# A change to a kernel

A Trainium2 kernel in raw Bass. Each change is traced through the code before it is run; then its result is given, and at the end why.

## The inputs

From the reference program:

~~~python
D_MODEL = 1024
BATCH = 1
SEQ = 256
DEPTH = 2
HEAD_DIM = 64
GROUP_W = D_MODEL // 4
MIX_W = 4 * GROUP_W
DIFF_HEADS = GROUP_W // HEAD_DIM
DIFF_QK_DIM = HEAD_DIM // 2
CONV_W = GROUP_W
CONV_KERNEL = 31
GMLP_HEADS = GROUP_W // HEAD_DIM
GMLP_W = GROUP_W
CHUNK = 128
FOX_HEADS = GROUP_W // HEAD_DIM
FOX_W = GROUP_W
D_FF = ((8 * D_MODEL // 3 + 127) // 128) * 128
Q_BLOCK = 128
N_MOD = 9
EPS = 1e-6
NEG_INF = -1e30
DIFF_Q0 = 0
DIFF_K0 = DIFF_Q0 + DIFF_HEADS * 2 * DIFF_QK_DIM
DIFF_V0 = DIFF_K0 + DIFF_HEADS * 2 * DIFF_QK_DIM
CONV0 = DIFF_V0 + DIFF_HEADS * HEAD_DIM
GMLP0 = CONV0 + 2 * CONV_W
FOX_Q0 = GMLP0 + 2 * GMLP_W
FOX_K0 = FOX_Q0 + FOX_W
FOX_V0 = FOX_K0 + FOX_W
FOX_F0 = FOX_V0 + FOX_W
IN_COLS = FOX_F0 + FOX_HEADS
DIL_GROUPS = ((128, 1), (512, 4), (2048, 16))
HEADS_PER_DIL_GROUP = 4
N_HEADS_A = HEADS_PER_DIL_GROUP * len(DIL_GROUPS)
N_HEADS_B = 6
N_HEADS_C = 6
N_HEADS = N_HEADS_A + N_HEADS_B + N_HEADS_C
MIX_WIDTH = N_HEADS * HEAD_DIM
def setup_inputs(seed=0):
    out = dict(first_inputs(seed))
    for name, value in second_inputs(seed + 1).items():
        if name != "x":
            out[name + "_2"] = value
    return out
def setup_inputs(seed=0):
    import zlib
    import numpy as np
    out = dict(_drawn_inputs(seed))
    spreads = {}
    factors = {'diff_qk_g': 7.763,
     'diff_out_g': 5.028,
     'conv_b': 7.022,
     'conv_norm_g': 5.49,
     'conv_norm_b': 8.0,
     'gmlp_norm_g': 8.0,
     'gmlp_norm_b': 8.0,
     'gmlp_bs': 3.074,
     'fox_qk_g': 8.0}
    for name, (base, spread) in spreads.items():
        noise = np.random.default_rng([zlib.crc32(name.encode()), seed]).standard_normal(out[name].shape)
        drawn = base * np.exp(spread * noise) if base else spread * noise
        out[name] = jnp.asarray(drawn.astype(out[name].dtype))
    for name, factor in factors.items():
        out[name] = (out[name] * factor).astype(out[name].dtype)
    return out
~~~

## The kernel

This version passes the check below. Parts that the changes do not touch are left out, as marked.

~~~python
from contextlib import ExitStack
import math
import numpy as np
import concourse.bass as bass
from concourse import mybir
F32 = mybir.dt.float32
F32R = mybir.dt.float32r
ALU = mybir.AluOpType
ACT = mybir.ActivationFunctionType
AX = mybir.AxisListType
P = 128
D = 1024
S = 256
L = 2
KT = D // P
# ... lines 16 to 24 left out
RING = 4
SCW = 384
# ... lines 27 to 40 left out
    at, parts = {}, []
    def put(name, a):
        at[name] = sum(p.shape[1] for p in parts)
# ... lines 44 to 63 left out
        for half in (0, 8):
# ... lines 65 to 77 left out
    before = (k < q).astype(np.float32)
    before = np.concatenate([before[:P, :], before[P:, P:]], axis=1)
# ... lines 80 to 96 left out
class Engine:
# ... lines 98 to 113 left out
    def step(self, mark=None, sem=None, by=1):
        s = sem or self.own
        self.count[s.name] = self.count.get(s.name, 0) + by
        if mark:
            self.plan.marks[self.part, mark] = (s.name, self.part, self.count[s.name])
        return by
# ... lines 120 to 124 left out
        return sum(self.old.totals.get((name, q), 0) for q in PARTS[:PARTS.index(part)]) + n
    def at(self, mark=None):
        if mark is None:
            return self._value(self.own.name, self.part, self.count.get(self.own.name, 0))
        if not self.old.marks:
            return 1
        for part in PARTS[PARTS.index(self.part)::-1]:
            if (part, mark) in self.old.marks:
                return self._value(*self.old.marks[part, mark])
        raise KeyError(mark)
# ... lines 135 to 139 left out
    def freed(self, phase, i, before=False):
        return self._chunks(phase, (START[phase] + i) // RING + (1 if before else 2),
                            CHUNKS["one"] // RING, CHUNKS["two"] // RING)
    def arrived(self, phase, i):
        n = START[phase] + i
        y = 2 if phase in TWO else 0
        loads = n // RING + 1 + (y if phase in TWO and n >= START["y"] else 0)
        return 16 * self._chunks(phase, loads, CHUNKS["one"] // RING, CHUNKS["two"] // RING + y)
# ... lines 148 to 152 left out
for _phases in (ONE, TWO):
    _at = 0
    for _name, _n in _phases.items():
        START[_name] = _at
        _at += _n
FF_PARTS = ((0, 6), (6, 6), (12, 5), (17, 5))
# ... lines 159 to 165 stand in the diff
        _at += (ONE if _part == "one" else TWO)[_name]
    SPLIT_CHUNKS[_part] = _at
    assert _at % 2 == 0
ADA_AT = {("f1in", p): 3 + p for p in range(1, 9)}
ADA_AT.update({("f1out", g): 12 + g for g in range(4)})
ADA_AT.update({("f2in", p): 15 + p for p in range(1, 7)})
# ... lines 172 to 180 left out
Z_UNITS = (("ca", (0, 1), 768, False), ("cg", (2, 3), 1024, False), ("dq", (4,), 0, False), ("dk", (5,), 256, False),
# ... lines 182 to 191 left out
Z2_BETWEEN = between_heads()
def slot_of(phase, i):
    return (START[phase] + i) % RING
def split_slot(phase, i):
    return (SPLIT_START[phase] + i) % 2
def k_tiles(phase, i):
    if phase in ("f1out", "f2out"):
# ... lines 199 to 204 left out
def halves(phase, i):
    n = k_tiles(phase, i)[1]
    return (0, (n + 1) // 2), ((n + 1) // 2, n // 2)
# ... lines 208 to 211 left out
        self.name, self.kind, self.maps, self.out_tile, self.half = name, kind, maps, out_tile, half
HEADS_ONE = [Head(f"d{h}", "diff", [(4 * (h // 2) + 2 * (h % 2) + c, h // 2, h // 2, "causal") for c in range(2)],
                  h // 2, h % 2) for h in range(4)]
HEADS_ONE += [Head(f"x{h}", "fox", [(h, h // 2, h // 2, "causal")], h // 2, h % 2) for h in range(4)]
HEADS_TWO = [Head(f"a{j}", "soft", [(4 * g + j, (4 * g + j) // 2, (4 * g + j) // 2, f"window{g}") for g in range(3)],
                  j // 2, j % 2) for j in range(4)]
# ... lines 218 to 221 left out
ARENA = 20480 + 2 * 6 * SCW
def lag(heads, j):
    return 1 if len(heads[j].maps) == 3 else 2
STEPS_AFTER = 3
SLOTS = 6
# ... lines 227 to 229 left out
    last = {}
# ... lines 231 to 233 left out
        if kind in banks:
            kind, i = "bank", banks[kind][i]
        before = last.get((kind, i))
        last[kind, i] = frees
        return i, before
    for u, h in enumerate(heads):
        h.u, h.pair = u, u // 2
# ... lines 241 to 258 left out
def build(nc, dram, out, at, old):
    plan = Plan()
    with ExitStack() as ctx:
# ... lines 262 to 265 left out
        bank = ctx.enter_context(nc.psum_tensor("bank", [P, 8, 512], F32))
        ring = sb("ring", RING, 8, 256)
        w_hi, w_lo = sb("w_hi", 2, 8, 256, dtype=F32R), sb("w_lo", 2, 8, 256, dtype=F32R)
        h = sb("h", KT, S)
        hn, hn_lo = sb("hn", KT, S, dtype=F32R), sb("hn_lo", KT, S, dtype=F32R)
# ... lines 271 to 283 left out
        def rounded(name, start, *dims):
            assert start + int(np.prod(dims)) <= ARENA
            return nc.alloc_sbuf_tensor_at(name, [P, *dims], dtype=F32R, offset=arena_at + 4 * start)
        def view(start, *dims):
            n = int(np.prod(dims))
            assert start + n <= ARENA
            v = arena[:, start:start + n]
            names = " ".join(f"d{i}" for i in range(len(dims)))
            if len(dims) == 1:
                return v
            return v.rearrange(f"p ({names}) -> p {names}", **{f"d{i}": d for i, d in enumerate(dims[1:], 1)})
        act_tmp = view(ARENA - 1024, 2, 512)
# ... lines 296 to 305 left out
        tile1, turned1 = view(0, SLOTS, SCW), view(SLOTS * SCW, SLOTS, SCW)
# ... lines 307 to 315 left out
        qd, kd, vd, qf, kf, vf, mix, fa, fb, yp, cv, u_, vg, ft, od, cg, cd, qs, rr = place.values()
        rows = view(8192, L, P)
        rows_cw = view(8192 + 256, L, P)
        rows_ws = view(8192 + 512, L, 4, P)
        rows_n2 = view(8192 + 1536, P)
        rows_c = view(8192 + 1664, P)
        q2 = view(0, 24, S)
# ... lines 323 to 330 stand in the diff
        result, result_rows = view(0, KT, S), view(KT * S, 2, D)
        def tab(name, n=P, off=0):
            return const[:, at[name] + off:at[name] + off + n]
        ident, ones = tab("ident"), tab("ones")
        norm_total, norm_rstd = bank[:, 4, 0:S], bank[:, 4, S:2 * S]
        normed = bank[:, 5:7, 0:S]
        eps = tab("eps", 1)
        tensor_done, scalar_done = sem("tensor_done"), sem("scalar_done")
        vector_done, pool_done = sem("vector_done"), sem("pool_done")
        weights_used = sem("weights_used")
# ... lines 341 to 343 left out
        weights_free = [sem(f"weights_free_{i}") for i in range(RING)]
        weights_in = [sem(f"weights_in_{i}") for i in range(RING)]
# ... lines 346 to 362 left out
        def _(sp):
# ... lines 364 to 461 left out
            for layer in eng.layers("one"):
                ffn("f1", dram["ffn1_w_in"], dram["ffn1_w_out"], layer)
                for _, chunks, col, _ in Z_UNITS:
                    for j, i in enumerate(chunks):
                        nk = 8 // len(chunks)
# ... lines 467 to 470 left out
            for layer in eng.layers("two"):
                for _, chunks, col, _ in Z2_UNITS:
                    for j, i in enumerate(chunks):
                        nk = 8 // len(chunks)
# ... lines 475 to 482 left out
                for i in range(16):
                    k0, nk = DN_PARTS[i % 4]
# ... lines 485 to 491 left out
        def _(pool):
            eng = Engine(pool, pool_done, plan, old)
            def split(phase, i):
                r, q = slot_of(phase, i), split_slot(phase, i)
                for half, done in enumerate((weights_split, weights_free[r])):
                    k0, n = halves(phase, i)[half]
                    ks = slice(half * 4, half * 4 + n)
                    pool.wait_ge(weights_rounded, eng.split_chunk(phase, i) * 2 + half + 1)
# ... lines 500 to 510 stand in the diff
        @block.tensor
        def _(pe):
            eng = Engine(pe, tensor_done, plan, old)
            mm = pe.matmul
            for slot in weights_free:
                pe.sem_inc(slot, 1)
            pe.sem_inc(weights_used, eng.step(None, weights_used, 4))
            def turn(dst, src, mark=None):
                n = src.shape[0]
                i = pe.transpose(dst, src, ident[0:n, 0:n])
                if mark:
                    i.then_inc(tensor_done, eng.step(mark))
            def terms(out, w, w_lo, x, x_lo, token_major, start, stop):
                for i, (a, b) in enumerate(((w, x), (w, x_lo), (w_lo, x))):
                    if token_major:
                        a, b = b, a
                    last = mm(out, a, b, start=start and i == 0, stop=stop and i == 2)
                return last
            def half_ready(phase, i, half):
                if half == 0:
                    pe.wait_ge(weights_split, eng.split_chunk(phase, i) + 1)
                else:
                    pe.wait_ge(weights_free[slot_of(phase, i)], eng.freed(phase, i))
            def product(phase, chunks, outs, token_major=False, free=(), first=None, part=(0, 1)):
# ... lines 535 to 539 left out
                for i in chunks:
                    q = split_slot(phase, i)
                    for half, (k0, n) in enumerate(halves(phase, i)):
# ... lines 543 to 545 left out
                        steps = [(c, k) for k in range(n) for c in range(2)] if first \
                            else [(c, k) for c in range(2) for k in range(n)]
                        for c, k in steps:
                            ws, xs = cols(c)
                            kx, kw = k_tiles(phase, i)[0] + k0 + k, half * 4 + k
# ... lines 551 to 556 left out
            def out_product(phase, chunks, x, outs, done, free, last_x):
                total = sum(k_tiles(phase, i)[1] for i in chunks)
                for i in chunks:
# ... lines 560 to 562 left out
                    for half, (k0, n) in enumerate(halves(phase, i)):
                        half_ready(phase, i, half)
                        for c in range(2):
                            if i == chunks[0] and half == 0:
                                for by, mark in free[c:c + 1]:
                                    pe.wait_ge(by, eng.at(mark))
                            ws = slice(c * P, (c + 1) * P)
                            for k in range(n):
                                kx, kw = k_tiles(phase, i)[0] + k0 + k, half * 4 + k
                                last = terms(outs[c], w_hi[:, q, kw, ws], w_lo[:, q, kw, ws], x[:, kx, 0], x[:, kx, 1],
                                             False, kx == 0, kx == total - 1)
                            if c == 1:
                                last.then_inc(weights_used, eng.step(f"used {phase} {i}" if half else
# ... lines 576 to 598 stand in the diff
                pe.wait_ge(vector_done, eng.at(f"h {n}"))
                mm(norm_total, ones, square[:], start=False, stop=True) \
                    .then_inc(tensor_done, eng.step(f"sum {n}"))
            def ada_reduce(layer, c):
# ... lines 603 to 720 left out
            def attention(heads, q_of, tile, tt, filler):
                for i in range(len(heads) + STEPS_AFTER):
                    if i < len(heads):
                        scores(heads[i], *q_of(heads[i])[:2])
                    filler(i, 0)
                    if i < len(heads) and len(heads[i].maps) == 3:
                        scores(heads[i], *q_of(heads[i])[:2], maps=(2,))
                    filler(i, 1)
                    for j, hd in enumerate(heads):
                        if j + lag(heads, j) == i:
                            turned(hd, *q_of(hd)[:2], tile)
                    for j, hd in enumerate(heads):
                        if j + lag(heads, j) + 1 == i:
                            outputs(hd, q_of(hd)[2], tt,
                                    f"heads {heads[0].name} {hd.pair - 2}" if hd.pair >= 2 else None)
            for layer in eng.layers("one"):
# ... lines 737 to 787 left out
                def between(i, rest):
# ... lines 789 to 792 left out
                    if i == 5:
# ... lines 794 to 796 left out
                        last.then_inc(tensor_done, eng.step("conv mean"))
                    if i == 6:
                        pe.wait_ge(scalar_done, eng.at("conv squares"))
                        for j in range(2):
                            last = mm(bank[:, 1, 0:S], ones, cg[:, j, :], start=(j == 0), stop=(j == 1))
                        last.then_inc(tensor_done, eng.step("conv var"))
                    if i == 8:
                        pe.wait_ge(vector_done, eng.at("conv centred"))
# ... lines 805 to 817 stand in the diff
                norm_sum("z2")
                def freed_by(p):
                    i = Z2_UNITS[p][0]
                    return (vector_done, f"by cos {i}") if i in ROTARY else (scalar_done, f"z2 out {i}")
                def z2_unit(p, part=(0, 1)):
                    _, chunks, _, tm = Z2_UNITS[p]
                    b = (bank[:, p % 4] if p < BEFORE_HEADS else bank[:, p % 2]).rearrange("p (c s) -> p c s", c=2)
                    before = p - (4 if p <= BEFORE_HEADS else 2)
                    product("z2", chunks, (b[:, 0], b[:, 1]), token_major=tm, part=part,
                            free=(freed_by(before),) if before >= 0 and 0 in part else (),
# ... lines 828 to 839 left out
                pe.wait_ge(scalar_done, eng.at("z2 out 14"))
                pe.wait_ge(vector_done, eng.at("unseen in parts"))
                def filler(i, rest):
                    for p, half in Z2_BETWEEN[i][1:] if rest else Z2_BETWEEN[i][:1]:
                        z2_unit(p, (half,))
                    if not rest:
                        return
                    for unit, step in ((15, 5), (16, 9), (5, 11), (11, 11), (17, 13)):
# ... lines 848 to 877 stand in the diff
                    product("up", (i,), (b[:, 0], b[:, 1]), first=None if i else "up",
                            free=((parts_done, f"up split {i - 4}"),) if i >= 4 else ())
                for g in range(4):
                    out_product("dn", tuple(range(4 * g, 4 * g + 4)), up2,
                                (bank[:, 2 * (g % 2), 0:S], bank[:, 2 * (g % 2) + 1, 0:S]), f"dn out {g}",
                                ((vector_done, f"dn squares {2 * g - 4}"), (vector_done, f"dn squares {2 * g - 3}"))
# ... lines 884 to 886 left out
            for t in range(2):
                for k in range(KT):
                    pe.wait_ge(vector_done, eng.at(f"normed k final {k}"))
# ... lines 890 to 894 left out
        def _(act):
# ... lines 896 to 913 left out
            def round_half(phase, i, half):
                r, q = slot_of(phase, i), split_slot(phase, i)
                k0, n = halves(phase, i)[half]
                act.wait_ge(weights_used, eng.split_chunk(phase, i) * 2 + half + 1)
                f(w_hi[:, q, half * 4:half * 4 + n], ring[:, r, k0:k0 + n], ACT.Copy).then_inc(weights_rounded, 1)
            def round_chunk(phase, i):
                act.wait_ge(weights_in[slot_of(phase, i)], eng.arrived(phase, i))
                for half in range(2):
                    round_half(phase, i, half)
# ... lines 923 to 1003 left out
            def copies(hd, tile, tt):
                if hd.kind == "stick":
# ... lines 1006 to 1008 left out
                    f(tt[:, hd.ps[0][0]], bank[:, hd.sb[0][0], 0:SCW], ACT.Exp) \
                        .then_inc(scalar_done, eng.step(f"copied {hd.name} 0"))
                    return
                for m in range(len(hd.pb)):
                    act.wait_ge(tensor_done, eng.at(f"turned {hd.name} {m}"))
                    if hd.ps[m][1]:
# ... lines 1015 to 1021 stand in the diff
                    between(i)
                    for j, hd in enumerate(heads):
# ... lines 1024 to 1029 stand in the diff
            norm_root("f1")
            copy_row(1)
            round_chunk("f1in", 0)
            copy_row(3)
            for layer in eng.layers("one"):
# ... lines 1035 to 1075 left out
                act.wait_ge(weights_used, eng.at("used z 10"))
# ... lines 1077 to 1079 left out
                act.wait_ge(weights_used, eng.at("used z 11"))
                f(vg[:], bank[:, 1].rearrange("p (c s) -> p c s", c=2), ACT.Gelu_apprx_tanh) \
                    .then_inc(scalar_done, eng.step("gate gelu"))
                functions(ln_exp)
                act.wait_ge(vector_done, eng.at("gate stats"))
                f(small[:, 20:22], small[:, 16:20].rearrange("p (c b) -> p c b", c=2)[:, :, 1], ACT.Ln, bias=eps) \
                    .then_inc(scalar_done, eng.step())
# ... lines 1087 to 1093 stand in the diff
                    if i == 6:
                        act.wait_ge(tensor_done, eng.at("conv var"))
                        f(rstd[:], bank[:, 1, 0:S], ACT.Ln, bias=eps, scale=1.0 / 256) \
                            .then_inc(scalar_done, eng.step())
                        act.wait_ge(scalar_done, eng.at())
                        f(rstd[:], rstd[:], ACT.Exp, scale=-0.5).then_inc(scalar_done, eng.step("conv rstd"))
                    if i == 7:
                        act.wait_ge(vector_done, eng.at("heads d0 1"))
                        f(qs[:, 0], od[:].rearrange("p a s -> p (a s)"), ACT.Square) \
                            .then_inc(scalar_done, eng.step("od squares"))
                    if i == 8:
                        group_rstd("od", 0, 0, 64)
                        functions("silu_and_others")
                        act.wait_ge(vector_done, eng.at("conv normed"))
                        for j in range(2):
                            f(mix[:, 2 + j, :], cd[:, j, :], ACT.Silu,
# ... lines 1110 to 1116 stand in the diff
                ffn("f2")
            for layer in eng.layers("two"):
                ahead[0] = 0
                round_to("z2", 1)
                norm("z2")
                def copy_out(p):
                    i, chunks, _, _ = Z2_UNITS[p]
                    act.wait_ge(weights_used, eng.at(f"used z2 {chunks[-1]}"))
# ... lines 1125 to 1136 left out
                    if i == 11:
                        dst = k2[:, 10:12, :]
                    elif i < 18:
                        dst = v2[:, :, 256 * (i - 12):256 * (i - 11)]
                    else:
                        dst = gates[:, 2 * (i - 18):2 * (i - 17), :]
                    f(dst, b, ACT.Copy).then_inc(scalar_done, eng.step(f"z2 out {i}"))
                for p in range(BEFORE_HEADS):
                    round_to("z2", Z2_UNITS[p][1][-1] + 1)
                    copy_out(p)
                round_to("z2", BEFORE_HEADS + 3)
                def between(i):
# ... lines 1149 to 1166 stand in the diff
                for i in range(16):
                    act.wait_ge(weights_used, eng.at(f"used up {i}"))
                    if i >= 2:
                        act.wait_ge(vector_done, eng.at(f"up squared {i - 2}"))
                    f(act_tmp[:, i % 2], bank[:, i % 4], ACT.Relu).then_inc(relu_done, eng.step(f"up relu {i}", relu_done))
# ... lines 1172 to 1175 left out
                    act.wait_ge(vector_done, eng.at(f"up squared {i}"))
                    f(up2[:, 2 * i:2 * i + 2, 0, :], bank[:, i % 4].rearrange("p (c s) -> p c s", c=2), ACT.Copy) \
                        .then_inc(relu_done, eng.step(f"up hi {i}", relu_done))
# ... lines 1179 to 1189 left out
        def _(dve):
            eng = Engine(dve, vector_done, plan, old)
            tt, ts, stt = dve.tensor_tensor, dve.tensor_scalar, dve.scalar_tensor_tensor
# ... lines 1193 to 1362 left out
                            .then_inc(vector_done, eng.step(f"scaled {hd.name}" if m == n - 1 and j else None))
            def pair_out(heads, i, dst):
                hd = heads[i]
                if hd.half == 0:
# ... lines 1367 to 1375 stand in the diff
                    if j:
                        dve.wait_ge(vector_done, eng.at())
                    for i in range(2):
# ... lines 1379 to 1385 left out
                        ins.then_inc(vector_done, eng.step("conv out" if j == CONV_K - 1 and i else None))
                tap[0] += n
            def attention(heads, tile, dst, filler):
                for i in range(len(heads) + STEPS_AFTER):
                    three = i < len(heads) and len(heads[i].maps) == 3
                    if i < len(heads):
                        maxima(heads[i], tile, (0, 1) if three else (0, 1, 2))
                    for j, hd in enumerate(heads):
                        if j + 1 == i:
                            scaling(hd, tile)
                    if three:
                        maxima(heads[i], tile, (2,))
                    for j in range(len(heads)):
                        if j + lag(heads, j) + 1 == i:
                            pair_out(heads, j, dst)
                    filler(i)
            for layer in eng.layers("one"):
# ... lines 1403 to 1495 left out
                for k, op in ((0, ALU.mult), (1, ALU.add)):
                    i = tt(vg[:], vg[:], gain[:, k:k + 1].to_broadcast([P, 2, 256]), op)
                    i.then_inc(vector_done, eng.step("gate normed" if k else None))
                    if not k:
                        dve.wait_ge(vector_done, eng.at())
                for j in range(4):
                    dve.wait_ge(tensor_done, eng.at(f"mixed {j // 2}"))
                    r = slice(64 * (j % 2), 64 * (j % 2) + 64)
                    dst = mix[r, 4 + j // 2, :].rearrange("p (c t) -> p c t", c=2)
                    b = bank[:, j // 2].rearrange("p (a c s) -> p a c s", a=2, c=2)[r, j % 2]
                    bias = par[r, O_BS + (j // 2) * P:O_BS + (j // 2 + 1) * P].rearrange("p (o t) -> p o t", o=1)
                    tt(dst, b, bias.to_broadcast([64, 2, P]), ALU.add).then_inc(vector_done, eng.step())
# ... lines 1508 to 1514 stand in the diff
                            stt(cd[:, j, :], bank[:, 0, 0:S], -1.0 / 256, cv[:, j, :], ALU.mult, ALU.add) \
                                .then_inc(vector_done, eng.step("conv centred" if j else None))
                    if i == 7:
                        dve.wait_ge(scalar_done, eng.at("conv rstd"))
                        for j in range(2):
                            tt(cd[:, j, :], cd[:, j, :], rstd[:], ALU.mult) \
                                .then_inc(vector_done, eng.step("conv normed" if j else None))
                    if i == 9:
                        dve.wait_ge(scalar_done, eng.at("od rstd"))
# ... lines 1524 to 1531 stand in the diff
                        k = 2 * i + c
                        add_last_square("seven f2" if k == KT - 1 else None)
# ... lines 1534 to 1540 stand in the diff
                dve.wait_ge(vector_done, eng.at())
                scale_norm("f2", lambda k: col(der, 16 + k), 48)
                ffn("f2", 64, layer)
            for layer in eng.layers("two"):
                if layer == 0:
                    for dst, src in ((ident_r, "ident"), (unseen, "before_neg")):
                        dve.tensor_copy(dst[:], tab(src)).then_inc(vector_done, eng.step("unseen in parts"))
# ... lines 1548 to 1554 left out
                for n, i in enumerate(ROTARY):
# ... lines 1556 to 1564 left out
                    if i < 6:
                        dst = q2[:, 4 * i:4 * i + 4, :].rearrange("p (t a) s -> p t a s", a=2)
# ... lines 1567 to 1571 left out
                        for m in range(2):
                            ts(dst[:, 0:t, m], rot[:, 0:t], tab("in64_eighth", 1, m), None, ALU.mult) \
                                .then_inc(vector_done, eng.step(f"rotated {i}" if m else None))
                    else:
                        k0 = 2 * (i - 6)
                        if half:
                            dve.tensor_copy(k2[:, k0 + 1, :], src[:, 1]).then_inc(vector_done, eng.step(f"by cos {i}"))
# ... lines 1579 to 1601 stand in the diff
                        add_last_square("seven up" if k == KT - 1 else None)
# ... lines 1603 to 1609 stand in the diff
                dve.wait_ge(vector_done, eng.at())
                scale_norm("up", lambda k: col(norm2, 16 + 8 * layer + k))
                for i in range(16):
                    dve.wait_ge(relu_done, eng.at(f"up relu {i}"))
                    tt(bank[:, i % 4], act_tmp[:, i % 2], bank[:, i % 4], ALU.mult) \
                        .then_inc(vector_done, eng.step(f"up squared {i}"))
                    dve.wait_ge(relu_done, eng.at(f"up hi {i}"))
                    two = slice(2 * i, 2 * i + 2)
                    tt(up2[:, two, 1, :], bank[:, i % 4].rearrange("p (c s) -> p c s", c=2), up2[:, two, 0, :],
                       ALU.subtract).then_inc(parts_done, eng.step(f"up split {i}", parts_done))
# ... lines 1620 to 1639 left out
    table, at = constant_tables()
# ... lines 1641 to 1648 left out
    _, counted = program(Plan())
    nc, _ = program(counted)
    r = run_bass_kernel_spmd(nc, [{f"in_{n}": a for n, a in arrays.items()}], core_ids=[0])
    return r.results[0]["out_0"]
~~~

## The check

Each version is built for the chip and then run in the instruction-level simulator with its race detector on. The run must end, and the outputs must be finite and agree with the reference within bounds. A version can fail by a data race, a semaphore race, a deadlock, NaN or inf, wrong values, a read of memory that it has not written, or a refusal by the build. The simulator fills memory that was never written with NaN and refuses most reads of bytes that still belong to an earlier tile.

## Change 1, to the kernel above

~~~diff
--- before.py
+++ after.py
@@ -159,7 +159,8 @@
 DN_PARTS = ((0, 8), (8, 8), (16, 8), (24, 8))
 assert sum(n for _, n in FF_PARTS) == FT
 SPLIT_START, SPLIT_CHUNKS = {}, {}
-for _part, _phases in (("one", ("f1in", "f1out", "z", "f2in", "f2out")), ("two", ("z2", "up", "dn"))):
+for _part, _phases in (("one", ("f1in", "f1out", "z", "o", "f2in", "f2out")),
+                       ("two", ("z2", "y", "wo", "up", "dn"))):
     _at = 0
     for _name in _phases:
         SPLIT_START[_name] = _at
@@ -323,8 +324,7 @@
         k2 = view(6144, 12, S)
         v2 = view(9216, 2, MIXW2)
         gates = view(12288, 24, S)
-        o2 = view(18432, KT, S)
-        merged = view(9216, KT, S)
+        o2, o2_lo = rounded("o2", 18432, KT, S), rounded("o2_lo", 0, KT, S)
         up2 = rounded("up2", 0, 32, 2, S)
         tile2, turned2 = view(20480, SLOTS, SCW), view(20480 + SLOTS * SCW, SLOTS, SCW)
         raw, by_cos = view(20480, 2, 2 * S), view(20480 + 4 * S, 2, S)
@@ -500,11 +500,11 @@
                     pool.tensor_tensor(w_lo[:, q, ks], ring[:, r, k0:k0 + n], w_hi[:, q, ks], ALU.subtract) \
                         .then_inc(done, 1)
             for layer in eng.layers("one"):
-                for phase in ("f1in", "f1out", "z", "f2in", "f2out"):
+                for phase in ("f1in", "f1out", "z", "o", "f2in", "f2out"):
                     for i in range(ONE[phase]):
                         split(phase, i)
             for layer in eng.layers("two"):
-                for phase in ("z2", "up", "dn"):
+                for phase in ("z2", "y", "wo", "up", "dn"):
                     for i in range(TWO[phase]):
                         split(phase, i)
             eng._close()
@@ -576,23 +576,25 @@
                                                                      f"half used {phase} {i}", weights_used))
                             elif half and i == chunks[-1]:
                                 last.then_inc(tensor_done, eng.step(done))
-            def plain_product(phase, chunks, x, outs, done, parts=((0, KT),), free=()):
-                total = sum(n for _, n in parts)
-                for i, (k0, nk) in zip(chunks, parts):
-                    s = slot_of(phase, i)
-                    for c in range(2):
-                        if i == chunks[0]:
+            def output(phase, i, outs, done, free=(), ready=None):
+                q = split_slot(phase, i)
+                for half, (k0, n) in enumerate(halves(phase, i)):
+                    half_ready(phase, i, half)
+                    steps = [(c, k) for k in range(n) for c in range(2)] if ready \
+                        else [(c, k) for c in range(2) for k in range(n)]
+                    for c, k in steps:
+                        kx, ws = k0 + k, slice(c * P, (c + 1) * P)
+                        if kx == 0:
                             for by, mark in free[c:c + 1]:
                                 pe.wait_ge(by, eng.at(mark))
-                        if c == 0:
-                            pe.wait_ge(weights_in[s], eng.arrived(phase, i))
-                        for k in range(nk):
-                            last = mm(outs[c], ring[:, s, k, c * P:(c + 1) * P], x[:, k0 + k, :],
-                                      start=(k0 + k == 0), stop=(k0 + k == total - 1))
-                        if c == 1:
-                            last.then_inc(weights_free[s], 1)
-                        elif i == chunks[-1]:
+                        if ready and c == 0:
+                            ready(kx)
+                        last = terms(outs[c], w_hi[:, q, half * 4 + k, ws], w_lo[:, q, half * 4 + k, ws], hn[:, kx],
+                                     hn_lo[:, kx], False, kx == 0, kx == KT - 1)
+                        if kx == KT - 1 and c == 0:
                             last.then_inc(tensor_done, eng.step(done))
+                    last.then_inc(weights_used, eng.step(f"used {phase} {i}" if half else
+                                                         f"half used {phase} {i}", weights_used))
             def norm_sum(n):
                 pe.wait_ge(vector_done, eng.at(f"seven {n}"))
                 mm(norm_total, ones, square_sum[:], start=True, stop=False)
@@ -805,13 +807,14 @@
                         group_sum("od", "group64", 0)
                 attention(HEADS_ONE, lambda hd: (qd, kd, vd) if hd.kind == "diff" else (qf, kf, vf),
                           tile1, turned1, between)
-                pe.wait_ge(vector_done, eng.at("heads d0 3"))
-                pe.wait_ge(vector_done, eng.at("od normed"))
-                pe.wait_ge(scalar_done, eng.at("conv done"))
+                def mix_ready(k):
+                    mark = {0: "mix parts 0", 2: "mix parts 1", 4: "mix parts 2", 6: "heads d0 2", 7: "heads d0 3"}.get(k)
+                    if mark:
+                        pe.wait_ge(vector_done, eng.at(mark))
                 for i in range(4):
-                    plain_product("o", (i,), mix, (bank[:, 2 * (i % 2), 0:S], bank[:, 2 * (i % 2) + 1, 0:S]), f"o {i}",
-                                  free=((vector_done, f"h o {2 * i - 4}"), (vector_done, f"h o {2 * i - 3}"))
-                                  if i >= 2 else ())
+                    output("o", i, (bank[:, 2 * (i % 2), 0:S], bank[:, 2 * (i % 2) + 1, 0:S]), f"o {i}",
+                           free=((vector_done, f"h o {2 * i - 4}"), (vector_done, f"h o {2 * i - 3}")) if i >= 2 else (),
+                           ready=mix_ready if i == 0 else None)
                 norm_sum("f2")
                 ffn("f2", layer)
             for layer in eng.layers("two"):
@@ -848,30 +851,34 @@
                         if step == i:
                             pe.wait_ge(scalar_done, eng.at(f"z2 out {unit}"))
                 attention(HEADS_TWO, lambda hd: (q2, k2, v2), tile2, turned2, filler)
-                y_parts = (("a", 0, 2), ("b", 2, 3), ("c", 5, 3))
-                for i in range(4):
-                    s = slot_of("y", i)
-                    pe.wait_ge(weights_in[s], eng.arrived("y", i))
+                def y_product(i):
+                    q = split_slot("y", i)
                     if i == 0:
                         pe.wait_ge(scalar_done, eng.at("z2 out 29"))
                     if i >= 2:
-                        pe.wait_ge(vector_done, eng.at(f"merged {i - 2}"))
-                    for br, (_, k0, nk) in enumerate(y_parts):
-                        if i == 0:
-                            pe.wait_ge(vector_done, eng.at(f"heads a0 {(1, 4, 7)[br]}"))
-                        b = bank[:, 3 * (i % 2) + br].rearrange("p (c s) -> p c s", c=2)
+                        pe.wait_ge(vector_done, eng.at(f"merged parts {i - 2}"))
+                    for half, (k0, n) in enumerate(halves("y", i)):
+                        half_ready("y", i, half)
                         for c in range(2):
-                            for k in range(nk):
-                                last = mm(b[:, c], ring[:, s, k0 + k, c * P:(c + 1) * P], o2[:, k0 + k, :],
-                                          start=(k == 0), stop=(k == nk - 1))
-                        if br == 1:
-                            last.then_inc(tensor_done, eng.step(f"y {i}"))
-                    last.then_inc(weights_free[s], 1)
-                pe.wait_ge(vector_done, eng.at("merged 3"))
+                            for k in range(k0, k0 + n):
+                                br = 0 if k < 2 else 1 if k < 5 else 2
+                                if i == c == 0 and k in (0, 2, 5):
+                                    pe.wait_ge(vector_done, eng.at(f"heads a0 {(1, 4, 7)[br]}"))
+                                ws = slice(c * P, (c + 1) * P)
+                                b = bank[:, 3 * (i % 2) + br].rearrange("p (c s) -> p c s", c=2)
+                                last = terms(b[:, c], w_hi[:, q, k, ws], w_lo[:, q, k, ws], o2[:, k], o2_lo[:, k],
+                                             False, k in (0, 2, 5) and c == 0, k in (1, 4, 7) and c == 1)
+                        last.then_inc(weights_used, eng.step(f"used y {i}" if half else f"half used y {i}", weights_used))
+                def merged_ready(k):
+                    if k % 2 == 0:
+                        pe.wait_ge(vector_done, eng.at(f"merged parts {k // 2}"))
                 for i in range(4):
-                    plain_product("wo", (i,), merged, (bank[:, 2 * (i % 2), 0:S], bank[:, 2 * (i % 2) + 1, 0:S]),
-                                  f"wo {i}", free=((vector_done, f"h wo {2 * i - 4}"),
-                                                   (vector_done, f"h wo {2 * i - 3}")) if i >= 2 else ())
+                    y_product(i)
+                for i in range(4):
+                    b = 0 if i % 2 else 6
+                    output("wo", i, (bank[:, b, 0:S], bank[:, b + 1, 0:S]), f"wo {i}",
+                           free=((vector_done, f"h wo {2 * i - 4}"), (vector_done, f"h wo {2 * i - 3}")) if i >= 2 else (),
+                           ready=merged_ready if i == 0 else None)
                 norm_sum("up")
                 for i in range(16):
                     b = bank[:, i % 4].rearrange("p (c s) -> p c s", c=2)
@@ -1015,7 +1022,16 @@
                         act.wait_ge(tensor_done, eng.at(hd.ps[m][1]))
                     f(tt[:, hd.ps[m][0]], bank[:, hd.pb[m][0], 0:SCW], ACT.Copy) \
                         .then_inc(scalar_done, eng.step(f"copied {hd.name} {m}"))
-            def attention(heads, tile, tt, between, after):
+            def pair_high(heads, i, dst):
+                hd = heads[i]
+                if hd.half == 0 or hd.kind == "diff":
+                    return
+                act.wait_ge(tensor_done, eng.at(f"out {hd.name}"))
+                b = bank[:, 6 + hd.pair % 2].rearrange("p (a s) -> p a s", a=2)
+                for a in range(2):
+                    f(dst(hd)[64 * a:64 * a + 64], b[64 * a:64 * a + 64, a], ACT.Copy) \
+                        .then_inc(scalar_done, eng.step(f"high {heads[0].name} {hd.pair}" if a else None))
+            def attention(heads, tile, tt, dst, between, after):
                 for i in range(len(heads) + STEPS_AFTER):
                     if i < len(heads):
                         exps(heads[i], tile)
@@ -1024,6 +1040,9 @@
                         if j + lag(heads, j) == i:
                             copies(hd, tile, tt)
                     after(i)
+                    for j in range(len(heads)):
+                        if j + lag(heads, j) + 1 == i:
+                            pair_high(heads, j, dst)
             def copy_row(c):
                 act.wait_ge(tensor_done, eng.at(f"first ada row {c}"))
                 f(ada_row[:, c // 2], bank[0:1, 1, :], ACT.Copy).then_inc(scalar_done, eng.step(f"ada row {c}"))
@@ -1087,7 +1106,17 @@
                 act.wait_ge(scalar_done, eng.at())
                 f(small[:, 20:22], small[:, 20:22], ACT.Exp, scale=-0.5) \
                     .then_inc(scalar_done, eng.step("gate rstd"))
+                def mix_high(t, mark):
+                    act.wait_ge(vector_done if mark != "conv done" else scalar_done, eng.at(mark))
+                    f(hn[:, 2 * t:2 * t + 2], mix[:, 2 * t:2 * t + 2], ACT.Copy) \
+                        .then_inc(scalar_done, eng.step(f"mix high {t}"))
                 def between(i):
+                    if i == 0:
+                        mix_high(2, "mixed out")
+                    if i in (2, 3):
+                        round_chunk("o", i - 2)
+                    if i == 9:
+                        mix_high(0, "od normed")
                     if i == 5:
                         act.wait_ge(vector_done, eng.at("conv centred"))
                         f(cg[:], cd[:], ACT.Square).then_inc(scalar_done, eng.step("conv squares"))
@@ -1110,7 +1139,10 @@
                               bias=par[:, R_CONV_NB + j:R_CONV_NB + j + 1],
                               scale=par[:, R_CONV_G + j:R_CONV_G + j + 1]) \
                                 .then_inc(scalar_done, eng.step("conv done" if j else None))
-                attention(HEADS_ONE, tile1, turned1, lambda i: None, between)
+                        mix_high(1, "conv done")
+                attention(HEADS_ONE, tile1, turned1, lambda hd: hn[:, 6 + hd.out_tile], lambda i: None, between)
+                for i in range(2, 4):
+                    round_chunk("o", i)
                 ahead[0] = 0
                 round_to("f2in", 1)
                 norm("f2", 48)
@@ -1149,18 +1181,38 @@
                     for p, half in Z2_BETWEEN[i + 1] if i + 1 < len(Z2_BETWEEN) else ():
                         if half == 0:
                             round_to("z2", p + 2)
+                    if i + 1 == len(Z2_BETWEEN) - 1:
+                        round_chunk("y", 0)
                 def after(i):
                     for p, half in Z2_BETWEEN[i]:
                         if half == 1:
                             copy_out(p)
-                attention(HEADS_TWO, tile2, turned2, between, after)
+                attention(HEADS_TWO, tile2, turned2, lambda hd: o2[:, hd.out_tile], between, after)
                 functions("sigmoid_and_others")
-                for i in range(4):
-                    if i == 2:
-                        act.wait_ge(scalar_done, eng.at("z2 out 29"))
+                def open_gates(i):
                     for br in range(3):
                         g = gates[:, 8 * br + 2 * i:8 * br + 2 * i + 2, :]
                         f(g, g, ACT.Sigmoid).then_inc(scalar_done, eng.step(f"gate {i}" if br == 2 else None))
+                def merged_high(i):
+                    act.wait_ge(vector_done, eng.at(f"merged {i}"))
+                    f(hn[:, 2 * i:2 * i + 2], bank[:, 3 * (i % 2)].rearrange("p (c s) -> p c s", c=2), ACT.Copy) \
+                        .then_inc(scalar_done, eng.step(f"merged high {i}"))
+                round_chunk("y", 1)
+                act.wait_ge(scalar_done, eng.at("z2 out 29"))
+                open_gates(0)
+                open_gates(1)
+                round_chunk("y", 2)
+                open_gates(2)
+                open_gates(3)
+                round_chunk("y", 3)
+                merged_high(0)
+                round_chunk("wo", 0)
+                merged_high(1)
+                round_chunk("wo", 1)
+                merged_high(2)
+                merged_high(3)
+                round_chunk("wo", 2)
+                round_chunk("wo", 3)
                 ahead[0] = 0
                 round_to("up", 1)
                 norm("up")
@@ -1367,9 +1419,16 @@
                     return
                 dve.wait_ge(tensor_done, eng.at(f"out {hd.name}"))
                 b = bank[:, 6 + hd.pair % 2].rearrange("p (a s) -> p a s", a=2)
+                if hd.kind != "diff":
+                    dve.wait_ge(scalar_done, eng.at(f"high {heads[0].name} {hd.pair}"))
                 for a in range(2):
-                    dve.tensor_copy(dst(hd)[64 * a:64 * a + 64], b[64 * a:64 * a + 64, a]) \
-                        .then_inc(vector_done, eng.step(f"heads {heads[0].name} {hd.pair}" if a else None))
+                    r = slice(64 * a, 64 * a + 64)
+                    if hd.kind == "diff":
+                        i = dve.tensor_copy(dst(hd)[r], b[r, a])
+                    else:
+                        high, low = dst(hd)
+                        i = tt(low[r], b[r, a], high[r], ALU.subtract)
+                    i.then_inc(vector_done, eng.step(f"heads {heads[0].name} {hd.pair}" if a else None))
             tap = [0]
             def conv_taps(n):
                 for j in range(tap[0], min(tap[0] + n, CONV_K)):
@@ -1508,7 +1567,13 @@
                     dve.wait_ge(vector_done, eng.at())
                     tt(dst, dst, u_[r, j // 2, :].rearrange("p (c t) -> p c t", c=2), ALU.mult) \
                         .then_inc(vector_done, eng.step("mixed out" if j == 3 else None))
+                def mix_low(t):
+                    dve.wait_ge(scalar_done, eng.at(f"mix high {t}"))
+                    two = slice(2 * t, 2 * t + 2)
+                    tt(hn_lo[:, two], mix[:, two], hn[:, two], ALU.subtract).then_inc(vector_done, eng.step(f"mix parts {t}"))
                 def between(i):
+                    if i == 1:
+                        mix_low(2)
                     if i == 5:
                         dve.wait_ge(tensor_done, eng.at("conv mean"))
                         for j in range(2):
@@ -1524,8 +1589,11 @@
                         for j in range(2):
                             stt(mix[:, j, :], od[:, j, :], col(der, 38), rr[:, 0, j * S:(j + 1) * S],
                                 ALU.mult, ALU.mult).then_inc(vector_done, eng.step("od normed" if j else None))
+                        mix_low(1)
+                        mix_low(0)
                 attention(HEADS_ONE, tile1,
-                          lambda hd: od[:, hd.out_tile, :] if hd.kind == "diff" else mix[:, 6 + hd.out_tile, :],
+                          lambda hd: od[:, hd.out_tile, :] if hd.kind == "diff" else
+                          (hn[:, 6 + hd.out_tile], hn_lo[:, 6 + hd.out_tile]),
                           between)
                 for i in range(4):
                     for c in range(2):
@@ -1534,7 +1602,7 @@
                         if c == 0:
                             dve.wait_ge(tensor_done, eng.at(f"o {i}"))
                         else:
-                            dve.wait_ge(weights_free[slot_of("o", i)], eng.freed("o", i))
+                            dve.wait_ge(weights_used, eng.at(f"used o {i}"))
                         stt(h[:, k, :], bank[:, 2 * (i % 2) + c, 0:S], col(mod, 40 + k), h[:, k, :],
                             ALU.mult, ALU.add).then_inc(vector_done, eng.step(f"h o {k}"))
                         take_square(h[:, k, :], "h f2" if k == KT - 1 else None)
@@ -1579,23 +1647,23 @@
                         tt(k2[:, k0:k0 + t, :], rot[:, 0:t], by_cos[:, 0:t], ALU.add) \
                             .then_inc(vector_done, eng.step(f"rotated {i}"))
                     dve.wait_ge(vector_done, eng.at())
-                attention(HEADS_TWO, tile2, lambda hd: o2[:, hd.out_tile, :], lambda i: None)
+                attention(HEADS_TWO, tile2, lambda hd: (o2[:, hd.out_tile], o2_lo[:, hd.out_tile]), lambda i: None)
                 for i in range(4):
-                    dve.wait_ge(tensor_done, eng.at(f"y {i}"))
+                    branches = [bank[:, 3 * (i % 2) + br].rearrange("p (c s) -> p c s", c=2) for br in range(3)]
+                    gate = [gates[:, 8 * br + 2 * i:8 * br + 2 * i + 2, :] for br in range(3)]
+                    total = branches[0]
                     dve.wait_ge(scalar_done, eng.at(f"gate {i}"))
-                    dst = merged[:, 2 * i:2 * i + 2, :]
-                    t = act_tmp[:, 0].rearrange("p (c s) -> p c s", c=2)
-                    for br in range(3):
-                        if br == 2:
-                            dve.wait_ge(weights_free[slot_of("y", i)], eng.freed("y", i))
-                        b = bank[:, 3 * (i % 2) + br].rearrange("p (c s) -> p c s", c=2)
-                        g = gates[:, 8 * br + 2 * i:8 * br + 2 * i + 2, :]
-                        tt(t if br else dst, b, g, ALU.mult).then_inc(vector_done, eng.step())
+                    dve.wait_ge(weights_used, eng.at(f"half used y {i}"))
+                    tt(total, total, gate[0], ALU.mult).then_inc(vector_done, eng.step())
+                    dve.wait_ge(weights_used, eng.at(f"used y {i}"))
+                    for br in (1, 2):
+                        t = act_tmp[:, br - 1].rearrange("p (c s) -> p c s", c=2)
+                        tt(t, branches[br], gate[br], ALU.mult).then_inc(vector_done, eng.step())
                         dve.wait_ge(vector_done, eng.at())
-                        if br:
-                            tt(dst, dst, t, ALU.add) \
-                                .then_inc(vector_done, eng.step(f"merged {i}" if br == 2 else None))
-                            dve.wait_ge(vector_done, eng.at())
+                        tt(total, total, t, ALU.add).then_inc(vector_done, eng.step(f"merged {i}" if br == 2 else None))
+                    dve.wait_ge(scalar_done, eng.at(f"merged high {i}"))
+                    two = slice(2 * i, 2 * i + 2)
+                    tt(hn_lo[:, two], total, hn[:, two], ALU.subtract).then_inc(vector_done, eng.step(f"merged parts {i}"))
                 for i in range(4):
                     for c in range(2):
                         k = 2 * i + c
@@ -1603,7 +1671,7 @@
                         if c == 0:
                             dve.wait_ge(tensor_done, eng.at(f"wo {i}"))
                         else:
-                            dve.wait_ge(weights_free[slot_of("wo", i)], eng.freed("wo", i))
+                            dve.wait_ge(weights_used, eng.at(f"used wo {i}"))
                         tt(h[:, k, :], bank[:, 2 * (i % 2) + c, 0:S], h[:, k, :], ALU.add) \
                             .then_inc(vector_done, eng.step(f"h wo {k}"))
                         take_square(h[:, k, :], "h up" if k == KT - 1 else None)
~~~

### Trace

1. Hunks, in order.
 - Phase table: adds "o", "y" and "wo" to the split phases.
 - Views: `o2` becomes F32R at 18432, `o2_lo` is new at 0, `merged` goes.
 - Pool: splits the three phases too.
 - PE: `plain_product` becomes `output`, on `w_hi`/`w_lo` and `hn`/`hn_lo`, counting `weights_used`.
 - PE layer one: `mix_ready`. PE layer two: `y_product`, `merged_ready`, and "wo" in banks 6,7 or 0,1.
 - ACT: `pair_high`, `mix_high`, `merged_high`, new `round_chunk` calls.
 - DVE: the `low` subtraction in `pair_out`, `mix_low`, merging inside PSUM, and `weights_used` waits in the h updates.

2. Split slots. "one" gains 4 chunks and "two" gains 8, so `_at % 2 == 0` keeps its parity. Pool increments `weights_free[r]` once per chunk, after the second half, replacing the removed PE increment one for one. `freed` counts the same total.

3. `o2_lo` space. KT*S = 2048 elements from 0, overlapping `q2` tiles 0 to 7; `o2` ends at 20480, where `tile2` begins. Does a low part overwrite a query still needed? Pair 0 writes tile 0, read as a query only by a0 (`4 * g + j`). Pair 1 writes tile 1, read by a1. Tiles 2 to 7 belong to a heads, which are finished by pairs 2 to 7. The write waits for `out {hd.name}`, and PE matmuls complete in program order, so those score reads are over.

4. `pair_high`. ACT waits `out`, reads bank 6 + pair % 2 and writes `high`; DVE waits `high ...` and then subtracts. Both engines touch one bank, but in sequence. The PE reuse wait on `heads ... pair-2` is a DVE mark behind both. The subtraction has one PSUM input and one SBUF input, which is legal.

5. Layer one mixing. `mix_high(2)` waits "mixed out", `mix_low(2)` waits "mix high 2". At step 9 DVE does "od normed", then `mix_low(1)` (high done at ACT step 8), then `mix_low(0)`, which needs ACT's step 9. ACT step 9 needs "od normed", already issued by DVE. No cycle. Whether every z product has finished reading `hn[:, 4:6]` by "mixed out" depends partly on left-out lines.

6. "o" products. PE i=0 writes banks 0,1 and i=1 writes 2,3; i=2 waits "h o 0" and "h o 1". DVE reads `2 * (i % 2) + c`: the same banks. c=0 is marked by `tensor_done` at kx=7; c=1 is covered by `used o i`, attached to the last matmul, whose c is 1 in either step order. Agreement.

7. `y_product`, i=0: half 0 has k 0..3, half 1 has k 4..7. Branch 0 (k 0,1) is whole in half 0. Start flags fall on k=0,2,5 with c=0. The Trainium skill's PSUM page says a first_mm clears the written bits of the entire bank, so the c=1 columns' first write overwrites. Does c=1 come after c=0's start in each bank? Yes: in half 0 for banks 0 and 1, in half 1 for bank 2. Branch 1's k=4 accumulates over k=2,3. Values hold.

8. DVE merging i=0: waits `half used y 0`, multiplies bank 0 in place while PE is in banks 1,2 (k=4..7), then waits `used y 0` for those. Each add follows a wait on its own product. `merged_high` reads bank 0 after "merged 0", and DVE subtracts after "merged high 0". y 2 returns to banks 0..2 after "merged parts 0". `act_tmp` overlaps `turned2`, whose PE readers precede y in program order.

9. Circular waits in layer two? ACT order: y1, gates, y2, y3, high 0, wo0, high 1, wo1, high 2, high 3, wo2, wo3. y3's rounding needs y1 used, and y1 has no merged wait. wo0 needs y2 used, which needs "merged parts 0", which follows high 0. wo1 needs y3, which needs "merged parts 1", after high 1. wo2 needs wo0 used, which needs "merged parts 3", after high 3. This closes without a cycle.

10. "wo" banks. PE: `b = 0 if i % 2 else 6`, with outputs `bank[:, b]` and `bank[:, b + 1]`. i=0 writes 6,7; i=1 writes 0,1; i=2 writes 6,7; i=3 writes 0,1. The DVE consumer keeps the context line `tt(h[:, k, :], bank[:, 2 * (i % 2) + c, 0:S], h[:, k, :], ALU.add)`: i=0 reads 0,1; i=1 reads 2,3; i=2 reads 0,1; i=3 reads 2,3. The two never agree: for i=0 DVE adds bank 0, which holds the merged total of y 2, and never the product in bank 6.

11. Is that only a wrong value, or also unordered? DVE i=0, c=0 waits `wo 0`, then reads bank 0. PE finishes wo 0 and proceeds to i=1: `free` is `()` for i < 2 and `ready` is None, leaving only `half_ready("wo", 1, ...)`. ACT issued `round_chunk("wo", 1)` before `merged_high(2)`, so those weights do not depend on "h wo 0". PE writes `bank[:, 0, 0:S]` with start=True while DVE reads the same columns; no semaphore joins them. The same holds for c=1: DVE waits `used wo 0` and reads bank 1, which PE writes in wo 1's c=1 steps. Both streams are released by the end of wo 0, so they really meet, and the Trainium skill's PSUM page calls a PE write against a VectorE read of one bank and quadrant a collision.

12. Remaining: for i=2, PE's waits on "h wo 0" and "h wo 1" guard banks 6,7, which DVE does not read. DVE i=2 reads bank 0 after wo 2, while PE wo 3 waits "h wo 0"-style marks 2 and 3, so that pair is ordered on stale wo 1 data.

13. Weighing. The layer-one part and y trace cleanly on the printed lines. The bank disagreement in "wo" yields an unordered PE write and DVE read of bank 0 at the first wo products of layer two, on every schedule; the wrong h values would only be seen at the end comparison. The forecast is a data race, with wrong values behind it.

Verdict before the run: it fails with a data race (chance of passing: 3 in 100).

### Result

The version failed with a data race.

~~~text
PsumBankConflict: PSUM bank conflict (core 0): DVE READ(bank) and the earlier PE WRITE(bank) both use PSUM bank 0, partitions 0-31, and nothing orders them: the earlier instruction is PE instruction #9982 and engine DVE is only synchronized with PE instructions through #9967.
Prior Instruction I-13436 :  PE Matmult out=[dt.float32@bank_set:[[4096, 128], [1, 256]]] in=[dt.float32r@hn_set+768:[[2048, 128], [1, 256]], dt.float32r@w_lo_set+2816:[[4096, 128], [1, 128]]] start_tensor_calc=False stop_tensor_calc=False tile_size=(128, 128) tile_position=(0, 0) 
Current Instruction I-24613 : DVE TensorTensor wait:S[tensor_done]>=194 out=[dt.float32@h_set:[[2048, 128], [1, 256]]] in=[dt.float32@bank_set:[[4096, 128], [1, 256]], dt.float32@h_set:[[2048, 128], [1, 256]]] op=AluOpType.add  update:S[vector_done]++1
~~~

## Trying a fix

Step 10 found this fault and step 11 its missing order. DVE I-24613 is the first "h wo" addition, reading bank 0 after tensor_done 194; PE #9982 is wo 1 writing that bank at k=3. The consumer needs the producer's map, banks 6,7 and 0,1.

~~~diff
--- before.py
+++ after.py
@@ -1673,5 +1673,5 @@
                         else:
                             dve.wait_ge(weights_used, eng.at(f"used wo {i}"))
-                        tt(h[:, k, :], bank[:, 2 * (i % 2) + c, 0:S], h[:, k, :], ALU.add) \
+                        tt(h[:, k, :], bank[:, (0 if i % 2 else 6) + c, 0:S], h[:, k, :], ALU.add) \
                             .then_inc(vector_done, eng.step(f"h wo {k}"))
                         take_square(h[:, k, :], "h up" if k == KT - 1 else None)
~~~

DVE now reads banks 6,7 for even products and 0,1 for odd ones, so the existing waits on "h wo" marks guard the banks PE reuses. Bank 6 is free after "heads a0 7", and the norm's later use of banks 5 and 6 follows the additions. No count or space changes. The remaining risk is a later fault hidden behind this one, in the norm, the up phase or the final values. Chance of passing: 87 in 100.

The patched version passed the check.

The patched version passed, so the run confirms that the "wo" banks were the fault that stopped the check; it was not run on a chip. The patch cures it: each addition reads the bank that PE wrote for it, and no wait or count is added. It gives up no overlap and no part of the change. The printed "o" hunk already agrees with its consumer and needs no such edit.

## Why change 1 failed

The deciding rule, in the message and in the Trainium skill's PSUM page, is that a PE write and a DVE read of one bank and quadrant must be ordered. Before the change, `plain_product` wrote the banks that DVE reads, and the `h wo` waits guarded their reuse. On a chip (not run) the wrong-bank read gives wrong `h`, and the page adds a collision error if the two overlap.

The trace in hindsight. Steps 10 and 11 decided it, comparing the two bank formulas and finding no wait between wo 1's write and the first add.

Step 12 is false where it says "so that pair is ordered". PE's wo 3 waits for `h wo 2` and `h wo 3`, both from DVE's i=1; the DVE i=2 reads of banks 0 and 1 signal `h wo 4` and `h wo 5`, which wo 3 does not await. That pair is unordered too. The patch moves those reads to banks 6,7, which wo 3 does not write.

Step 9 lists all the gates before y2. In the code `open_gates(2)` and `open_gates(3)` come after `round_chunk("y", 2)`. That closes no cycle, because rounding y2 waits only for its load and for y0 to be used, and neither needs a gate.

Step 13's wrong values follow from the code, but the failing run stopped at the race and did not show them. The patched version's pass settles step 5's doubt about `hn[:, 4:6]`, which rested on left-out lines, for the simulator only.

To carry over. When a change moves a product to other PSUM banks, recompute the bank index in its consumer for each trip, and check that each reuse wait covers the last reader of that same bank, directly or through a later mark.
